# A change to a kernel

A Trainium2 kernel in raw Bass. Each change is traced through the code before it is run; then its result is given, and at the end why.

## The inputs

From the reference program:

~~~python
D_MODEL = 2048
BATCH = 1
SEQ = 256
DEPTH = 1
CHUNK = 64
Q_BLOCK = 128
ROPE_THETA = 500000.0
ROPE_FRACTION = 4
NORM_EPS = 1e-6
ATTN_HEAD_DIM = 128
ATTN_WIDTH = D_MODEL // 2
ATTN_HEADS = ATTN_WIDTH // ATTN_HEAD_DIM
ATTN_KV_HEADS = max(1, ATTN_HEADS // 4)
KV_WIDTH = ATTN_KV_HEADS * ATTN_HEAD_DIM
IDX_HEADS = 8
IDX_HEAD_DIM = 64
TOPK_MAX = 256
RWKV_HEAD_DIM = 64
RWKV_WIDTH = D_MODEL - ATTN_WIDTH
RWKV_HEADS = RWKV_WIDTH // RWKV_HEAD_DIM
DECAY_LORA = 64
ICLR_LORA = 64
GATE_LORA = 64
GN_EPS = 64e-5
MIX_WIDTH = ATTN_WIDTH + RWKV_WIDTH
D_FF = 5632
PROJ_SPLITS = (ATTN_WIDTH, KV_WIDTH, KV_WIDTH,
               IDX_HEADS * IDX_HEAD_DIM, IDX_HEAD_DIM, IDX_HEADS,
               RWKV_WIDTH, RWKV_WIDTH, RWKV_WIDTH,
               DECAY_LORA, ICLR_LORA, GATE_LORA)
PROJ_WIDTH = sum(PROJ_SPLITS)
kernel_name = 'hymba_dsa_rwkv7_macaron_block'
~~~

The reference program's inputs, by name, type and shape:

~~~text
x: float32 [1, 256, 2048]
ffn1_norm: float32 [1, 2048]
ffn1_w_gate: float32 [1, 2048, 5632]
ffn1_w_up: float32 [1, 2048, 5632]
ffn1_w_down: float32 [1, 5632, 2048]
mix_norm: float32 [1, 2048]
w_in: float32 [1, 2048, 5384]
w_out: float32 [1, 2048, 2048]
rwkv_mu_r: float32 [1, 1024]
rwkv_mu_k: float32 [1, 1024]
rwkv_mu_v: float32 [1, 1024]
rwkv_mu_w: float32 [1, 64]
rwkv_mu_a: float32 [1, 64]
rwkv_mu_g: float32 [1, 64]
rwkv_w0: float32 [1, 1024]
rwkv_w2: float32 [1, 64, 1024]
rwkv_a0: float32 [1, 1024]
rwkv_a2: float32 [1, 64, 1024]
rwkv_g2: float32 [1, 64, 1024]
rwkv_k_k: float32 [1, 1024]
rwkv_k_a: float32 [1, 1024]
rwkv_r_k: float32 [1, 16, 64]
rwkv_gn_gain: float32 [1, 1024]
rwkv_gn_bias: float32 [1, 1024]
ffn2_norm: float32 [1, 2048]
ffn2_w_gate: float32 [1, 2048, 5632]
ffn2_w_up: float32 [1, 2048, 5632]
ffn2_w_down: float32 [1, 5632, 2048]
final_norm: float32 [2048]
~~~

## The kernel

This version passes the check below. Parts that the changes do not touch are left out, as marked.

~~~python
from contextlib import ExitStack
import numpy as np
import concourse.bass as bass
from concourse import mybir
F32 = mybir.dt.float32
F32R = mybir.dt.float32r
ALU = mybir.AluOpType
ACT = mybir.ActivationFunctionType
AX = mybir.AxisListType
P = 128
D = 2048
S = 256
TB = S // P
F = 5632
COLS = 512
KD = D // P
# ... lines 17 to 19 left out
RW = 1024
NT = RW // P
SLOTS = 4
KT = 2
GD = KD // KT
GF = KF // KT
FC = F // COLS
DC = D // COLS
# ... lines 28 to 56 left out
        half = rot // 2
# ... lines 58 to 72 left out
def build(nc, a, out):
    with ExitStack() as ctx:
# ... lines 75 to 84 left out
        arena = sb("arena", [P, 11 * UNIT // 4])
        xh = sb("xh", [P, KD, S], F32R)
        xl = sb("xl", [P, KD, S], F32R)
# ... lines 88 to 92 left out
        ident = consts[:, 0:128]
# ... lines 94 to 106 left out
        rstd = ss[:, :, 2:4]
        stage = sb("stage", [P, 2, TB, COLS])
        silu, act = stage[:, 0], stage[:, 1]
# ... lines 110 to 113 left out
        def at(name, shape, where, unit=0, plus=0, dt=F32):
            return nc.alloc_sbuf_tensor_at(name, shape, dt, offset=address[where.name] + unit * UNIT + plus)
        KB = 1024
        fgain = consts[:, 768:768 + D]
        hh = at("hh", [P, KF, S], arena, dt=F32R)
        hl = at("hl", [P, KF, S], arena, plus=KF * S * 4, dt=F32R)
# ... lines 120 to 136 left out
        rows_of = at("rows_of", [P, TB, P], arena, 5, 4 * KB)
# ... lines 138 to 140 left out
        akv = at("akv", [P, TB, RW], arena, 5)
# ... lines 142 to 147 left out
        states = (at("state0", [P, NT, C], arena, 7), at("state1", [P, NT, C], arena, 7, 2 * KB))
        sa = at("sa", [P, RW], arena, 7, 4 * KB)
        hstat = at("hstat", [P, 3, S], arena, 8)
        b_tok = at("b_tok", [P, TB, RW], arena, 8)
        lora_g = at("lora_g", [P, RW], arena, 8, 4 * KB)
        nsys = at("nsys", [P, 1024], arena, 9)
        tinv = at("tinv", [P, 1024], arena, 9, 4 * KB)
        t_plain = at("t_plain", [P, 2 * RH, 32], arena, 9)
        xm = at("xm", [P, 2 * RH, 32], arena, 9, 4 * KB)
# ... lines 157 to 159 left out
        top8 = at("top8", [P, 8], arena, 10, 2 * KB)
        top = [at(f"top{i}", [P, 3 * AH], arena, 10, 2 * KB + 64 + 96 * i) for i in range(TB)]
        packed = at("packed", [P, 2, S], arena, 10, 3 * KB)
        rk = (at("rk0", [P, 4, S], arena, 10), at("rk1", [P, 4, S], stage))
        rk_hi = at("rk_hi", [P, NT, S], arena, 9, dt=F32R)
        rk_lo = (at("rk_lo0", [P, 4, S], arena, 10, dt=F32R), at("rk_lo1", [P, 4, S], stage, dt=F32R))
        lora_gs = at("lora_gs", [P, 1, S], arena, 10, 5 * KB)
        lora_wa = at("lora_wa", [P, 1, S], arena, 10, 6 * KB)
        kr = at("kr", [P, 2, S], arena, 10, 6 * KB)
# ... lines 169 to 174 stand in the diff
        att = ((at("att00", [P, 4, P], arena, 0), at("att01", [P, 4, S], arena, 0, 2 * KB)),
               (at("att10", [P, 4, P], xh), at("att11", [P, 4, S], xh, plus=2 * KB)))
        prob_t = ((at("prob_t00", [P, 1, 4, P], arena, 2), at("prob_t01", [P, 2, 4, P], arena, 2, 2 * KB)),
                  (at("prob_t10", [P, 1, 4, P], xl), at("prob_t11", [P, 2, 4, P], xl, plus=2 * KB)))
        mix_hi_at = (at("mix_hi0", [P, NT, S], arena, 5, dt=F32R), at("mix_hi1", [P, NT, S], arena, 6, dt=F32R))
        mix_lo_at = (at("mix_lo0", [P, NT, S], arena, 7, dt=F32R), at("mix_lo1", [P, NT, S], arena, 8, dt=F32R))
        xq = [(at(f"xq{c}", [P, TB, COLS], arena, (1, 3, 4)[c]), at(f"xr{c}", [P, 1024], arena, (1, 3, 4)[c], 4 * KB))
# ... lines 182 to 195 left out
        psA = pb("psA", [P, TB, COLS])
        psB = pb("psB", [P, TB, COLS])
        psT = pb("psT", [P, 2 * COLS])
        psM = pb("psM", [P, 2 * COLS])
        pA, pB = (ps[:, :, :].rearrange("p b c -> p (b c)") for ps in (psA, psB))
        pT, pM = psT[:, :], psM[:, :]
        PER = 2 * GD
        m0 = FC * PER + DC * GF
# ... lines 204 to 206 left out
        group_used = sem("group_used")
# ... lines 208 to 240 left out
        in_read = sem("in_read")
# ... lines 242 to 255 left out
        def load_group(sp, src, base, n, per, j, ncol=COLS):
# ... lines 257 to 262 left out
        def split_hi(base, n, per, j, ncol=COLS):
# ... lines 264 to 267 left out
            if not (isinstance(n, int) and g + n * per < SLOTS):
                nc.scalar.wait_ge(group_used, n * per + g - SLOTS + 1)
            nc.scalar.copy(whi[:, slot, :, 0:ncol], raw[:, slot, :, 0:ncol]).then_inc(hi_ready, 1)
        def split_lo(base, n, per, j, ncol=COLS):
# ... lines 272 to 274 left out
            if not (isinstance(n, int) and g + n * per < SLOTS):
                nc.vector.wait_ge(group_used, n * per + g - SLOTS + 1)
            nc.vector.tensor_tensor(wlo[:, slot, :, 0:ncol], raw[:, slot, :, 0:ncol],
                                    whi[:, slot, :, 0:ncol].bitcast(F32), ALU.subtract).then_inc(lo_ready, 1)
        def wait_group(base, n, per, j):
            nc.tensor.wait_ge(lo_ready, n * per + base + j + 1)
        def project_tokens(ps, h, l, base, n, per, j, k0, first, last, ncol=COLS, between=None):
            wait_group(base, n, per, j)
            slot = (base + j) % SLOTS
            for t in range(KT):
                if t and between:
                    between()
                for tb in range(TB):
                    tok = slice(tb * P, tb * P + P)
                    for p, (lhs, rhs) in enumerate(((h, whi), (h, wlo), (l, whi))):
                        mm = nc.tensor.matmul(ps[:, tb, 0:ncol], lhs[:, k0 + t, tok], rhs[:, slot, t, 0:ncol],
                                              start=(first and t == 0 and p == 0),
                                              stop=(last and t == KT - 1 and p == 2))
            mm.then_inc(group_used, 1)
# ... lines 294 to 319 left out
        def inverse_dve(f):
            nc.vector.wait_ge(root_ready, f + 1)
            nc.vector.reciprocal(rstd[:, f, :], ss[:, f, 0:2]).then_inc(norm_step, 1)
# ... lines 323 to 331 left out
        def turn_x_quads(f, c):
# ... lines 333 to 336 left out
            into = xq_tiles(f, c)[0].rearrange("p b c -> p (b c)").rearrange("p (q h m j) -> p h m q j", q=4, m=4, h=TB)
# ... lines 338 to 475 left out
        def ffn_act(f, base, first_act):
            def silu_gate(n):
                nc.scalar.wait_ge(group_used, n * PER + (base + GD))
# ... lines 479 to 517 left out
        def ffn_dve(f, base, first_dve):
            def gate_up(n):
                nc.vector.wait_ge(silu_ready, n + (f * FC + 1))
                nc.vector.wait_ge(group_used, n * PER + (base + PER))
                if not (isinstance(n, int) and n == 0 and f == 0):
                    nc.vector.wait_ge(hl_ready, n + f * FC)
                for tb in range(TB):
                    last = nc.vector.scalar_tensor_tensor(act[:, tb, :], psB[:, tb, :], rstd[:, 2 * f, tb:tb + 1],
# ... lines 526 to 532 left out
            def turned_lo(n):
                nc.vector.wait_ge(hh_ready, n + (f * FC + 1))
                for tb in range(TB):
                    last = nc.vector.tensor_tensor(turned_tokens(hl, n, tb), landed[:, tb],
# ... lines 537 to 572 left out
        def add_down(f, down, c):
            nc.vector.wait_ge(group_used, down + (c + 1) * GF)
# ... lines 575 to 585 left out
        def turn_params():
            nc.tensor.wait_ge(const_landed, 16 * (6 + len(_CHANNELS)))
            nc.tensor.transpose(psM[:, 0:P], prow[:, :], ident)
            nc.tensor.transpose(psM[:, P:P + 2], prow2[:, :], ident[0:2, 0:2]).then_inc(params_turned, 1)
# ... lines 590 to 593 left out
        def ffn_pe(f, base):
            def chunk(n, first):
                if not first:
                    nc.tensor.wait_ge(silu_ready, n + f * FC)
                for j in range(GD):
                    if first and j % 2 == 0:
# ... lines 600 to 603 left out
                        elif j == 2:
# ... lines 605 to 610 left out
                    project_tokens(psA, xh, xl, base, n, PER, j, j * KT, j == 0, j == GD - 1,
# ... lines 612 to 614 left out
                elif f == 0:
                    turn_params()
                for j in range(GD):
                    project_tokens(psB, xh, xl, base, n, PER, GD + j, j * KT, j == 0, j == GD - 1)
# ... lines 619 to 622 left out
            down = base + FC * PER
            nc.tensor.wait_ge(silu_ready, (f + 1) * FC)
            nc.tensor.wait_ge(hl_ready, (f + 1) * FC - 1)
            for c in range(DC):
# ... lines 627 to 630 left out
                for j in range(GF):
                    if c == 0 and j == (KF - 4) // KT:
                        nc.tensor.wait_ge(hl_ready, (f + 1) * FC)
                    project_tokens((psA, psB)[c % 2], hh, hl, down, 0, 0, c * GF + j, j * KT,
# ... lines 635 to 638 left out
        KI, WI, LORA = 0, 64, 72
        SMALL = LORA + 192
        NCH = 11
        in_col = [None] + [rkv_col + i * COLS for i in (2, 3, 4, 5, 0, 1)] + [AW + 2 * KVW, AW, 0, COLS]
# ... lines 643 to 648 stand in the diff
                     + [(2, 1, j) for j in (2, 3)] + [(2, 0, j) for j in range(4)]
                     + [(3, part, j) for part in (1, 0) for j in range(4)])
        out_psum = (psA, psB, psM[:, :].rearrange("p (b c) -> p b c", b=TB), psB)
        def in_rows(k0, lo, hi):
            return rows(a["w_in"], k0)[:, :, lo:hi]
        def load_small(sp):
            sp.dma_start(consts[:, P:], a["consts"][:, P:]).then_inc(tables_landed, 16)
            for j in range(GD):
                g = m0 + j
# ... lines 658 to 660 left out
                for at, lo, hi in ((KI, ki_col, rkv_col), (LORA, lora_col, lora_col + 192)):
                    sp.dma_start(raw[:, slot, :, at:at + hi - lo], in_rows(j * KT, lo, hi))\
# ... lines 663 to 666 left out
        def load_in(sp, g0, g1):
            for g in range(g0, g1):
                c, j = g // GD, g % GD
                load_group(sp, in_rows(j * KT, in_col[c], in_col[c] + COLS), m0 + c * GD, 0, 0, j)
        def load_out(sp, g0, g1):
            for g in range(g0, g1):
                if g in (24, 26):
                    xq_store(sp, 2, (24, 26).index(g))
                if g in (27, 29):
                    xq_load(sp, 2, (27, 29).index(g))
                c, part, j = out_order[g]
                load_group(sp, rows(a["w_out"], (4 * part + j) * KT)[:, :, c * COLS:(c + 1) * COLS], w0_out, 0, 0, g)
# ... lines 679 to 681 left out
        def reload_x(sp):
            sp.wait_ge(x_stored, 16 * DC)
            full(sp, "ys", NCHUNK - 1)
            for c in range(DC):
                sp.dma_start(x[:, :, c * COLS:(c + 1) * COLS], x_dram[c]).then_inc(x_back, 16)
        def load_gate(queue):
            full(queue, "st", 2)
# ... lines 689 to 698 left out
        def mix_pool(pool):
            full(pool, "kn", 0)
            stored(pool, "kn", 0)
# ... lines 702 to 705 left out
        def project_channels(ps, cts, base, n, per, j, k0, first, last):
            slot = (base + j) % SLOTS
            for i, ct in enumerate(cts):
                for t in range(KT):
                    for p, (w, h) in enumerate(((whi, xh), (wlo, xh), (whi, xl))):
                        mm = nc.tensor.matmul(ps[:, i * S:(i + 1) * S], w[:, slot, t, ct * P:(ct + 1) * P],
                                              h[:, k0 + t, :], start=(first and t == 0 and p == 0 and i % 2 == 0),
                                              stop=(last and t == KT - 1 and p == 2), skip_group_check=True)
            return mm
        def project_small_tokens(ps, at, step, col, width, base, j, k0, first, last):
            slot = (base + j) % SLOTS
            for t in range(KT):
                for tb in range(TB):
                    tok = slice(tb * P, tb * P + P)
                    for p, (h, w) in enumerate(((xh, whi), (xh, wlo), (xl, whi))):
                        mm = nc.tensor.matmul(ps[:, at + tb * step:at + tb * step + width], h[:, k0 + t, tok],
                                              w[:, slot, t, col:col + width],
                                              start=(first and t == 0 and p == 0 and tb == 0),
                                              stop=(last and t == KT - 1 and p == 2), skip_group_check=True)
            return mm
        def win_small():
            for j in range(GD):
# ... lines 728 to 731 left out
                project_tokens(psA, xh, xl, m0, 0, 0, j, j * KT, j == 0, j == GD - 1, SMALL)
        def spread_scale():
            T.wait_ge(rows_ready, 3)
            ps = fill("scale", 0)
            for tb in range(TB):
                mm = T.matmul(ps[:, tb * P:(tb + 1) * P], rows_of[:, tb, :], ident, start=True, stop=True)
            filled(mm)
        def turn_small():
            T.wait_ge(in_read, 1)
            ps = fill("small", 0)
            for i, (lo, n) in enumerate(((0, P), (P, P), (2 * P, 64))):
                for tb in range(TB):
                    mm = T.transpose(ps[0:n, i * S + tb * P:i * S + tb * P + P], small_tok[:, tb, lo:lo + n], ident)
            filled(mm)
        def small_act():
            ps = full(A, "small", 0)
            A.copy(lora_wa[:, 0, :], ps[:, S:2 * S])
            A.copy(lora_gs[0:64, 0, :], ps[0:64, 2 * S:3 * S])
            aread(A.copy(qi[:, 4, :], ps[:, 0:S]), "small", 0)
        def win_groups(g0, g1):
            for g in range(g0, g1):
                c, j = g // GD, g % GD
                base = m0 + c * GD
                if c >= 2 and j == 0:
                    nc.tensor.wait_ge(in_read, c - 1)
                wait_group(base, 0, 0, j)
# ... lines 758 to 763 stand in the diff
                mm.then_inc(group_used, 1)
        def turned(ps, i):
            return ps[32 * i:32 * i + 32, :].rearrange("p (a j) -> p j a", j=32)
        def tiles(ps):
            return ps[:, :].rearrange("p (t s) -> p t s", s=S)
        def small_out():
            nc.scalar.wait_ge(group_used, m0 + GD)
            rstd_ready(nc.scalar, 1)
            nc.scalar.wait_ge(rows_ready, 1)
            for tb in range(TB):
                row = rstd[:, 1, tb:tb + 1]
                nc.scalar.activation(small_tok[:, tb, 0:64], psA[:, tb, KI:KI + 64], ACT.Copy, scale=row)
                nc.scalar.activation(small_tok[:, tb, 64:128], psA[:, tb, KI:KI + 64], ACT.Copy, scale=row)
                nc.scalar.activation(small_tok[:, tb, 128:320], psA[:, tb, LORA:LORA + 192], ACT.Copy, scale=row)
                last = nc.scalar.activation(widx[:, tb, :], psA[:, tb, WI:WI + IDX_HEADS], ACT.Copy,
                                            scale=widx_scale[:, tb:tb + 1])
            last.then_inc(in_read, 1)
# ... lines 781 to 793 stand in the diff
        def values_out():
            ps = (pA, pB)[KV_COL % 2]
            A.wait_ge(group_used, m0 + (KV_COL + 1) * GD)
            A.wait_ge(in_read, KV_COL)
            for tb in range(TB):
                if tb == TB - 1:
                    need(A, "kr_out")
                last = A.activation(vals[:, tb, :], tiles(ps)[:, 2 + tb, :], ACT.Copy, scale=rstd[:, 1, tb:tb + 1])
            last.then_inc(in_read, 1)
        def index_out():
            A.wait_ge(group_used, m0 + 8 * GD)
            A.wait_ge(in_read, 7)
            full(A, "bonus", 1)
            A.copy(qi[:, 0:4, :], tiles(pB)).then_inc(in_read, 1)
        def q_out(c):
            half = c - KV_COL - 1
            ps = (pA, pB)[c % 2]
            A.wait_ge(group_used, m0 + (c + 1) * GD)
            A.wait_ge(in_read, c)
            if half == 0:
                need(A, "k_roped")
                full(A, "m2", 0)
            for h in range(4):
                last = A.copy(packed[32 * h:32 * h + 32, 0, :], tiles(ps)[0:32, h, :])
            done(last, f"q_packed{half}")
            A.copy(q[:, 4 * half:4 * half + 4, :], tiles(ps)).then_inc(in_read, 1)
        def q_back(half):
            need(A, f"q{half}_roped")
            A.wait_ge(in_read, KV_COL + 2 + half)
            for h in range(4):
                last = A.copy(q[0:32, 4 * half + h, :], packed[32 * h:32 * h + 32, 0, :])
# ... lines 825 to 834 stand in the diff
                  ("ys", 2, T_), ("idx", 0, M_), ("ys", 3, T_), ("idx", 1, T_), ("idx", 2, M_), ("idx", 3, T_), ("mean", 0, M_),
                  ("mean", 1, T_), ("var", 0, M_), ("vb", 0, M_), ("vb", 1, T_), ("g", 0, M_),
                  ("g", 1, M_), ("qk", 0, T_), ("qk", 1, T_), ("pt", 0, M_), ("pt", 1, T_), ("qk", 2, M_), ("pv", 0, T_),
                  ("qk", 3, M_), ("pt", 2, T_), ("pt", 3, M_), ("pv", 1, T_)]
        pair = {(name, i): ps for name, i, ps in rounds}
        number = {(name, i): n for n, (name, i, ps) in enumerate(rounds)}
        before = {name: sum(pair[other] == pair[name] and number[other] < number[name] for other in number)
                  for name in number}
        def fill(name, i):
            if before[name, i]:
                nc.tensor.wait_ge(round_read[pair[name, i]], before[name, i])
            return PAIRS[pair[name, i]]
        def filled(mm):
            mm.then_inc(round_full, 1)
        def full(eng, name, i):
            eng.wait_ge(round_full, number[name, i] + 1)
            return PAIRS[pair[name, i]]
        def read(ins, name, i):
            ins.then_inc(round_read[pair[name, i]], 1)
        def stored(eng, name, i):
            eng.wait_ge(round_read[pair[name, i]], before[name, i] + 1)
        steps = {name: sem("done_" + name) for name in (
            "temp_zero", "shift1", "shift2", "shift3", "shift4", "shift5", "shift6", "k0", "k1", "v0", "v1", "r0", "r1",
# ... lines 858 to 874 left out
        def need(eng, name):
            eng.wait_ge(steps[name], 1)
# ... lines 877 to 881 left out
        V, A, T = nc.vector, nc.scalar, nc.tensor
# ... lines 883 to 887 left out
        def vread(ins, name, i):
            read(ins, name, i)
            stored(nc.vector, name, i)
# ... lines 891 to 893 left out
        def aread(ins, name, i):
            read(ins, name, i)
            stored(nc.scalar, name, i)
# ... lines 897 to 976 left out
        def shares_act(gr, tb):
            n = 2 * gr + tb
            need(A, f"recip{n}")
            for h in range(4):
                g = 2 * AH + 4 * gr + h
                last = A.activation(att[gr][tb][:, h, :], att[gr][tb][:, h, :], ACT.Copy, scale=top[tb][:, g:g + 1])
            done(last, f"shares{n}")
        def turned_probabilities_act(gr, tb):
            n = 2 * gr + tb
            ps = full(A, "pt", n)
# ... lines 987 to 992 left out
        def attended_hi(gr):
            full(A, "pv", gr)
            adone(A.copy(by_block(mix_hi_at[0][:, 4 * gr:4 * gr + 4, :]), attended(gr)), f"att_hi{gr}")
        def attended_lo(gr):
# ... lines 997 to 999 left out
            vread(step, "pv", gr)
        def logits_pe(gr, tb):
            nk = (tb + 1) * P
            ps = fill("qk", 2 * gr + tb)
# ... lines 1004 to 1006 left out
            filled(mm)
        def turn_probabilities_pe(gr, tb):
            n = 2 * gr + tb
            need(T, f"shares{n}")
            ps = fill("pt", n)
            for i in range(1 + tb):
                for h in range(4):
                    at = (4 * i + h) * P
                    mm = T.transpose(ps[:, at:at + P], att[gr][tb][:, h, i * P:(i + 1) * P], ident)
            filled(mm)
        def attend_pe(gr):
            ps = fill("pv", gr)
            for tb in range(TB):
                stored(T, "pt", 2 * gr + tb)
# ... lines 1021 to 1024 left out
            filled(mm)
        def col(name, t):
            c = 3 * KD + NT * _CHANNELS.index("rwkv_" + name) + t
            return pcol[:, c:c + 1]
        def cols(name):
            c = 3 * KD + NT * _CHANNELS.index("rwkv_" + name)
# ... lines 1031 to 1033 left out
        def lerp(arr, t0, n, tag, mus, rows_=P):
# ... lines 1035 to 1038 left out
            for t in range(n):
                last = V.scalar_tensor_tensor(part[:, t, :], diff[:, t, :], mus(t0 + t), part[:, t, :],
                                              ALU.mult, ALU.add)
            vdone(last, tag)
        def shifted(c):
            arr, name = ((k, "k"), (v, "v"), (r, "r"))[(c - 1) // 2]
            return arr, name, 4 * ((c - 1) % 2)
# ... lines 1046 to 1052 stand in the diff
        def lerp_dve(c):
            arr, name, t0 = shifted(c)
            need(V, f"shift{c}")
            m = NT * ("r", "k", "v").index(name) + t0
            for t in range(4):
                last = V.scalar_tensor_tensor(arr[:, t0 + t, :], arr[:, t0 + t, :], mu1[:, m + t:m + t + 1],
                                              temp[:, t, :], ALU.mult, ALU.add)
            vdone(last, f"{name}{(c - 1) % 2}")
        def mask_dve(name, i, dst, m):
            ps = full(V, name, i)
            vread(tt(dst[:, RH * i:RH * i + RH, :], ps[:, :].rearrange("p (j a) -> p j a", a=C),
                     mask2[:, m * C:(m + 1) * C].unsqueeze(1).to_broadcast([P, RH, C]), ALU.mult), name, i)
        def turn_system():
            for i in range(2):
                stored(V, "b0", i)
# ... lines 1068 to 1099 left out
        def scan_sa(c):
            half, blk = c % 2, c // 2
            hp = slice(64 * half, 64 * half + 64)
            ps = full(V, "sa", c)
            vread(tt(sa[hp, :], sa0[hp, blk, :], ps[hp, :], ALU.add), "sa", c)
        def scan_state(c):
            ps = full(V, "st", c)
# ... lines 1107 to 1109 left out
            if c == 0:
                vread(tt(new[:, :, :], s3, ends, ALU.mult), "st", 0)
            else:
                vread(tt(new[:, :, :], old[:, :, :], s3, ALU.add), "st", c)
                vdone(tt(new[:, :, :], new[:, :, :], ends, ALU.mult), f"state{c}")
        def scan_y(c):
# ... lines 1116 to 1118 left out
            vread(tt(yc, yc, ps[:, 0:COLS].rearrange("p (t s) -> p t s", s=C), ALU.add), "ys", c)
        def win_dve():
            def splits(g0, g1):
                for g in range(g0, g1):
                    split_lo(m0, 0, 0, g, SMALL if g < GD else COLS)
            splits(GD + 1, 14)
            stored(V, "small", 0)
            lerp(lora_wa, 0, 1, "lora_wa", lambda t: pcol2[:, 0:1])
            lerp(lora_gs, 0, 1, "lora_g", lambda t: pcol2[0:64, 1:2], 64)
            vdone(V.memset(temp[:, 0:4, 0:1], 0.0), "temp_zero")
            vdone(V.tensor_scalar(mu1[:, :], pcol[:, 3 * KD:3 * KD + 3 * NT], -1.0, 1.0, ALU.mult, ALU.add), "mu1")
# ... lines 1130 to 1138 stand in the diff
                    last = V.tensor_tensor_scan(lsum[:, t, :], keep, sw[:, t, :], 0.0, ALU.mult, ALU.add)
# ... lines 1140 to 1145 stand in the diff
            for t in range(NT):
                last = V.tensor_scalar(kmul[:, t, :], iclr[:, t, :], col("k_a", t), ka1[:, t:t + 1],
                                       ALU.mult, ALU.add)
            vdone(last, "kmul")
            splits(24, 27)
            in_out(2)
# ... lines 1152 to 1154 left out
            lerp_dve(2)
# ... lines 1156 to 1160 left out
            ps = full(V, "kn", 0)
            vread(V.tensor_scalar(hstat[:, 0, :], ps[:, 0:S], 1e-24, None, ALU.max), "kn", 0)
# ... lines 1163 to 1168 left out
            for i in range(2):
                ps = full(V, "kb", i)
                vread(V.scalar_tensor_tensor(kk[:, 4 * i:4 * i + 4, :], kk[:, 4 * i:4 * i + 4, :], -1.0, tiles(ps),
                                             ALU.mult, ALU.mult), "kb", i)
# ... lines 1173 to 1177 left out
            in_out(3)
            splits(38, 40)
            lerp_dve(3)
            splits(40, 42)
            turn_system()
            splits(42, 43)
# ... lines 1184 to 1192 stand in the diff
            splits(46, 47)
            substitute(3, 5)
            splits(47, 48)
            substitute(5, 7)
            splits(48, 49)
            substitute(7, 9)
            splits(49, 50)
            substitute(9, 11)
# ... lines 1201 to 1207 stand in the diff
            splits(53, 54)
            substitute(16, 18)
            splits(54, 55)
            substitute(18, 20)
# ... lines 1212 to 1217 stand in the diff
            turn_plain()
            splits(58, 59)
            turn_diagonal()
            in_out(6)
            splits(59, 60)
            lerp_dve(5)
            splits(60, 61)
            lerp_dve(6)
# ... lines 1226 to 1228 left out
            for t in range(NT):
                last = V.scalar_tensor_tensor(rk[t // 4][:, t % 4, :], r[:, t, :], col("r_k", t), k[:, t, :],
# ... lines 1231 to 1253 left out
            V.wait_ge(in_read, 8)
# ... lines 1255 to 1263 left out
            vdone(V.scalar_tensor_tensor(center[:, :], same_head, -1.0 / C, ident, ALU.mult, ALU.add), "center")
# ... lines 1265 to 1326 left out
        def win_act():
            def splits(g0, g1):
                for g in range(g0, g1):
                    split_hi(m0, 0, 0, g, SMALL if g < GD else COLS)
            def A_scale():
                ps = full(A, "scale", 0)
                aread(A.copy(token_scale[:, :], ps[:, 0:S]), "scale", 0)
            def sigmoids(name, dst, bias, i):
                ps = full(A, name, i)
                for t in range(4):
                    last = A.activation(dst[:, 4 * i + t, :], tiles(ps)[:, t, :], ACT.Sigmoid,
                                        bias=col(bias, 4 * i + t))
                aread(last, name, i)
            def kk_scaled(out, t0, t1, func):
                for t in range(t0, t1):
                    last = A.activation(out[:, t, :], k[:, t, :], func, scale=col("k_k", t))
# ... lines 1343 to 1350 left out
            adone(A.activation(lora_wa[0:64, 0, :], lora_wa[0:64, 0, :], ACT.Tanh), "tanh")
            need(A, "lora_g")
            A.activation(lora_gs[64:P, 0, :], lora_gs[0:64, 0, :], ACT.Sigmoid)
            adone(A.activation(lora_gs[0:64, 0, :], lora_gs[0:64, 0, :], ACT.Sigmoid), "gsig")
# ... lines 1355 to 1366 stand in the diff
            splits(24, 25)
            need(A, "k0")
            kk_scaled(ksq, 0, 4, ACT.Square)
            splits(25, 28)
            shift_act(2)
            kk_scaled(kk, 0, 4, ACT.Copy)
            splits(28, 29)
            need(A, "k1")
            adone(kk_scaled(ksq, 4, 8, ACT.Square), "kk_sq")
            adone(kk_scaled(kk, 4, 8, ACT.Copy), "kk_raw")
# ... lines 1377 to 1405 stand in the diff
                rows_ = slice(64 * i + 32, 64 * i + 64)
                last = A.copy(xm[rows_, :, :], ps[rows_, :].rearrange("p (j s) -> p j s", s=32))
            aread(last, "m1", 0)
            splits(60, 61)
            need(A, "r0")
            shift_act(6)
            copy_tokens("kt", k_tok, 0)
            splits(61, 63)
            ps = full(A, "m2", 0)
# ... lines 1415 to 1417 left out
            aread(last, "m2", 0)
            copy_tokens("kt", k_tok, 1)
# ... lines 1420 to 1424 left out
            for i in range(2):
                copy_tokens("sa0", sa0, i)
            splits(66, 67)
            for i in range(2):
                copy_tokens("gt", gt, i)
# ... lines 1430 to 1432 left out
            for i in range(2):
                stored(A, "bonus", i)
# ... lines 1435 to 1454 left out
            for i in range(2):
                ps = full(A, "mean", i)
                last = A.activation(ysq[:, 4 * i:4 * i + 4, :], tiles(ps), ACT.Square)
            done(last, "y_sq")
            for i in range(2):
                ps = full(A, "mean", i)
                for t in range(4):
                    last = A.activation(y[:, 4 * i + t, :], tiles(ps)[:, t, :], ACT.Copy, scale=col("gn_gain", 4 * i + t))
                aread(last, "mean", i)
            splits(81, 83)
            stored(A, "var", 0)
# ... lines 1466 to 1501 left out
        def copy_tokens(name, dst, i):
            ps = full(A, name, i)
            aread(A.copy(dst[:, i, :], ps[:, :]), name, i)
        def turned_in_place(name, dst):
            full(A, name, 1)
            for i in range(2):
                copy_tokens(name, dst, i)
# ... lines 1509 to 1664 left out
        def scan_sa_pe(c):
# ... lines 1666 to 1668 left out
            if c == 1:
                stored(T, "st", 0)
            else:
                need(T, f"state{c - 1}")
            ps = fill("sa", c)
# ... lines 1674 to 1677 left out
            filled(mm)
        def scan_state_pe(c):
            half, blk = c % 2, c // 2
            hs = slice(64 * half, 64 * half + 64)
            if c:
                stored(T, "sa", c)
            ps = fill("st", c)
            for t in range(NT):
                for par in range(2):
                    jj = par * NT + t
                    T.matmul(ps[64 * par:64 * par + 64, t * C:(t + 1) * C], b_tok[hs, blk, hcol(jj)],
# ... lines 1689 to 1693 left out
            filled(mm)
        def scan_y_pe(c):
            half, blk = c % 2, c // 2
            hs = slice(64 * half, 64 * half + 64)
            if c:
                stored(T, "sa", c)
            ps = fill("ys", c)
# ... lines 1701 to 1714 left out
            filled(mm)
        def win_pe():
            win_small()
            win_groups(GD, GD + 2)
            spread_scale()
            win_groups(GD + 2, 12)
            turn_small()
            win_groups(12, 15)
            T.wait_ge(lora_landed, 32)
            need(T, "tanh")
# ... lines 1725 to 1747 stand in the diff
            for i in range(2):
                stored(T, "vt", i)
                stored(T, "k0", i)
# ... lines 1751 to 1757 stand in the diff
            win_groups(58, 59)
            combine_second()
            win_groups(59, 60)
            turn_tokens("kt", lambda t, i: k[:, t, i * P:(i + 1) * P], (1,))
            win_groups(60, 62)
            stored(T, "m2", 0)
            for i in range(2):
                stored(T, "akv", i)
                stored(T, "at", i)
            by_chunk("sa0", lambda hs, b, jj: tt_all[hs, b * RH + jj, :], lambda hs, b, jj: akv[hs, b, jj * C:(jj + 1) * C])
            win_groups(62, 63)
            state_maps()
            win_groups(63, 64)
            for i in range(2):
                stored(T, "bt", i)
                stored(T, "kt", i)
                stored(T, "sa0", i)
            scan_state_pe(0)
            bonus_pe(0)
            win_groups(64, 65)
            for i in range(2):
                stored(T, "gt", i)
            scan_sa_pe(1)
            bonus_pe(1)
            win_groups(65, 66)
            need(T, "r_dec")
            systems("b1", iclr, r, (0,))
            win_groups(66, 67)
            scan_state_pe(1)
            systems("b1", iclr, r, (1,))
            win_groups(67, 68)
            scan_sa_pe(2)
            systems("k1", k, r, (0,))
            win_groups(68, 69)
            systems("k1", k, r, (1,))
            win_groups(69, 70)
            for i in range(2):
                stored(T, "b1", i)
                stored(T, "k1", i)
            scan_y_pe(0)
            win_groups(70, 71)
            scan_y_pe(1)
            scan_state_pe(2)
            win_groups(71, 72)
            scan_sa_pe(3)
            win_groups(72, 73)
            scan_y_pe(2)
            win_groups(73, 74)
# ... lines 1806 to 1808 left out
            win_groups(74, 75)
            index_pe(1)
            index_pe(2)
            win_groups(75, 76)
            index_pe(3)
            win_groups(76, 77)
            for c in range(NCHUNK):
                stored(T, "ys", c)
# ... lines 1817 to 1819 left out
            win_groups(77, 79)
# ... lines 1821 to 1840 left out
        def out_pe():
            for g in range(DC * GD):
                if g == 0:
                    need(T, "mix_lo0")
                    T.wait_ge(in_read, NCH - 1)
# ... lines 1846 to 1849 left out
                if g == 4:
                    T.wait_ge(in_read, NCH)
# ... lines 1852 to 1881 left out
        def out_dve():
            def add(c):
                V.wait_ge(group_used, w0_out + (16, 18, 24, 32)[c])
# ... lines 1885 to 1914 left out
        def mix_dve():
# ... lines 1916 to 1929 left out
            V.tensor_scalar(att_scale[:, :], rstd[:, 1, :], ATT_SCALE, None, ALU.mult).then_inc(rows_ready, 1)
            V.tensor_copy(rows_of[:, :, :], rstd[:, 1, :].unsqueeze(2).to_broadcast([P, TB, P])).then_inc(rows_ready, 1)
# ... lines 1932 to 1941 left out
        def _(sp):
# ... lines 1943 to 1951 left out
            for n, (scaled, c) in enumerate(((scaled_dve, 0), (scaled_act, 1), (scaled_dve, 3), (scaled_act, 2))):
                for tb in range(TB):
                    sp.wait_ge(scaled, TB * (n // 2) + tb + 1)
# ... lines 1955 to 1971 left out
        def _(act):
# ... lines 1973 to 2007 left out
            for c in (1, 2):
                act.wait_ge(gained, c + 1)
                for tb in range(TB):
                    xc = x[:, tb, c * COLS:(c + 1) * COLS]
                    nc.scalar.activation(xc, xc, ACT.Copy, scale=rstd[:, 3, tb:tb + 1]).then_inc(scaled_act, 1)
        @block.vector
        def _(dve):
# ... lines 2015 to 2043 left out
            nc.vector.wait_ge(group_used, base2 + FC * PER + DC * GF)
            for tb in range(TB):
                xc = x[:, tb, (DC - 1) * COLS:DC * COLS]
                nc.vector.scalar_tensor_tensor(xc, psB[:, tb, :], 0.5, xc, ALU.mult, ALU.add).then_inc(half_added, 1)
# ... lines 2048 to 2061 left out
        def _(pe):
            pe.wait_ge(first_landed, 32)
            turn_x(0, 0)
            nc.tensor.transpose(psM[:, 0:KD], prow[0:KD, :], ident[0:KD, 0:KD]).then_inc(params_turned, 1)
# ... lines 2066 to 2094 left out
~~~

## The check

Each version is built for the chip and then run in the instruction-level simulator with its race detector on. The run must end, and the outputs must be finite and agree with the reference within bounds. A version can fail by a data race, a semaphore race, a deadlock, NaN or inf, wrong values, a read of memory that it has not written, or a refusal by the build. The simulator fills memory that was never written with NaN and refuses most reads of bytes that still belong to an earlier tile.

## Change 1, to the kernel above

~~~diff
--- before.py
+++ after.py
@@ -169,6 +169,7 @@
         subst = at("subst", [P, 1024], stage)
         vals = at("vals", [P, TB, S], stage)
         qi = at("qi", [P, 5, S], stage, plus=2 * KB)
+        tokens = at("tokens", [P, TB, COLS], stage, plus=4 * KB)
         center = at("center", [P, P], stage, plus=7 * KB)
         bx0 = at("bx0", [P, 2 * RH, C], x)
         relu = at("relu", [P, 2, 4, S], arena, 2)
@@ -643,6 +644,7 @@
         m0 = FFN_GROUPS
         w0_out = m0 + NCH * GD
         KV_COL = 8
+        BY_TOKENS = (1, 3, 4, 5)
         out_order = ([(1, 1, j) for j in range(4)] + [(0, 1, j) for j in range(4)]
                      + [(c, 0, j) for c in (0, 1) for j in (0, 1)] + [(2, 1, j) for j in (0, 1)]
                      + [(c, 0, j) for c in (0, 1) for j in (2, 3)]
@@ -758,6 +760,9 @@
                 if c == KV_COL:
                     project_small_tokens(pA, 2 * S, S, 2 * P, 2 * P, base, j, j * KT, j == 0, j == GD - 1)
                     mm = project_channels(pA, (0, 1), base, 0, 0, j, j * KT, j == 0, j == GD - 1)
+                elif c in BY_TOKENS:
+                    project_tokens((psA, psB)[c % 2], xh, xl, base, 0, 0, j, j * KT, j == 0, j == GD - 1)
+                    continue
                 else:
                     mm = project_channels((pA, pB)[c % 2], range(4), base, 0, 0, j, j * KT,
                                           j == 0, j == GD - 1)
@@ -781,13 +786,31 @@
         def scaled(out, tiles_):
             n = out.shape[1]
             return tt(out, tiles_, token_scale[:, :].unsqueeze(1).to_broadcast([P, n, S]), ALU.mult)
+        def tokens_out(c):
+            A.wait_ge(group_used, m0 + (c + 1) * GD)
+            A.wait_ge(in_read, c)
+            if c != BY_TOKENS[0]:
+                full(A, "in", BY_TOKENS[BY_TOKENS.index(c) - 1])
+            for tb in range(TB):
+                last = A.activation(tokens[:, tb, :], (psA, psB)[c % 2][:, tb, :], ACT.Copy, scale=rstd[:, 1, tb:tb + 1])
+            last.then_inc(in_read, 1)
+        def turn_in(c):
+            T.wait_ge(in_read, c + 1)
+            ps = fill("in", c)
+            for i in range(4):
+                for tb in range(TB):
+                    mm = T.transpose(ps[:, i * S + tb * P:i * S + tb * P + P], tokens[:, tb, i * P:(i + 1) * P], ident)
+            filled(mm)
         def in_out(c):
+            half = 4 * ((c - 1) % 2)
+            into = (k, v, r)[(c - 1) // 2][:, half:half + 4, :]
+            if c in BY_TOKENS:
+                vread(V.tensor_copy(into, tiles(full(V, "in", c))), "in", c)
+                return
             ps = (pA, pB)[c % 2]
             nc.vector.wait_ge(group_used, m0 + (c + 1) * GD)
-            if c == 1:
-                stored(nc.vector, "scale", 0)
-            half = 4 * ((c - 1) % 2)
-            scaled((k, v, r)[(c - 1) // 2][:, half:half + 4, :], tiles(ps)).then_inc(in_read, 1)
+            stored(nc.vector, "scale", 0)
+            scaled(into, tiles(ps)).then_inc(in_read, 1)
         def keys_out():
             nc.vector.wait_ge(group_used, m0 + (KV_COL + 1) * GD)
             vdone(scaled(kr[:, :, :], tiles((pA, pB)[KV_COL % 2])[:, 0:2, :]), "kr_out")
@@ -825,10 +848,10 @@
             adone(last, f"q_back{half}")
         PAIRS = (pA, pB, pT, pM)
         T_, M_ = 2, 3
-        rounds = [("scale", 0, T_), ("small", 0, M_), ("z", 0, T_), ("za", 0, M_), ("z", 1, T_), ("za", 1, M_),
-                  ("kn", 0, T_), ("kb", 0, M_), ("kb", 1, T_), ("b0", 0, M_), ("b0", 1, T_), ("k0", 0, T_),
-                  ("k0", 1, M_), ("at", 0, T_), ("at", 1, M_), ("vt", 0, T_), ("vt", 1, M_), ("akv", 0, T_), ("akv", 1, M_),
-                  ("bt", 0, T_), ("bt", 1, M_), ("m1", 0, T_), ("kt", 0, M_), ("m2", 0, T_),
+        rounds = [("scale", 0, T_), ("small", 0, M_), ("z", 0, T_), ("za", 0, M_), ("z", 1, T_), ("za", 1, M_), ("in", 1, T_),
+                  ("kn", 0, T_), ("kb", 0, M_), ("kb", 1, T_), ("in", 3, T_), ("b0", 0, M_), ("b0", 1, T_), ("k0", 0, T_),
+                  ("k0", 1, M_), ("in", 4, M_), ("at", 0, T_), ("at", 1, M_), ("vt", 0, T_), ("vt", 1, M_), ("akv", 0, T_), ("akv", 1, M_),
+                  ("bt", 0, T_), ("bt", 1, M_), ("in", 5, M_), ("m1", 0, T_), ("kt", 0, M_), ("m2", 0, T_),
                   ("kt", 1, M_), ("sa0", 0, T_), ("sa0", 1, M_), ("gt", 0, T_), ("gt", 1, M_), ("st", 0, T_),
                   ("bonus", 0, M_), ("sa", 1, T_), ("bonus", 1, M_), ("b1", 0, M_), ("st", 1, T_), ("b1", 1, M_),
                   ("sa", 2, T_), ("k1", 0, M_), ("k1", 1, M_), ("ys", 0, T_), ("ys", 1, M_), ("st", 2, T_), ("sa", 3, T_),
@@ -1046,7 +1069,10 @@
         def shift_act(c):
             arr, name, t0 = shifted(c)
             need(A, ("temp_zero", "k0", "k1", "v0", "v1", "r0")[c - 1])
-            A.wait_ge(in_read, c + 1)
+            if c in BY_TOKENS:
+                stored(A, "in", c)
+            else:
+                A.wait_ge(in_read, c + 1)
             for t in range(4):
                 last = A.activation(temp[:, t, 1:S], arr[:, t0 + t, 0:S - 1], ACT.Copy, scale=col("mu_" + name, t0 + t))
             done(last, f"shift{c}")
@@ -1130,9 +1156,8 @@
             vdone(V.tensor_scalar(ka1[:, :], cols("k_a"), -1.0, 1.0, ALU.mult, ALU.add), "ka1")
             splits(14, 19)
             V.wait_ge(tables_landed, 16)
+            splits(19, 21)
             in_out(1)
-            splits(19, 21)
-            lerp_dve(1)
             for i in range(2):
                 stored(V, "z", i)
                 for t in range(4 * i, 4 * i + 4):
@@ -1140,6 +1165,7 @@
                 if i:
                     vdone(last, "lsum")
                 splits(21 + i, 22 + i)
+            lerp_dve(1)
             splits(23, 24)
             for i in range(2):
                 stored(V, "za", i)
@@ -1184,9 +1210,9 @@
             mask_dve("k0", 0, kx0, 0)
             mask_dve("k0", 1, kx0, 0)
             splits(43, 44)
-            in_out(4)
             substitute(0, 1)
             splits(44, 45)
+            in_out(4)
             substitute(1, 3)
             splits(45, 46)
             lerp_dve(4)
@@ -1201,7 +1227,6 @@
             splits(50, 51)
             substitute(11, 13)
             splits(51, 52)
-            in_out(5)
             substitute(13, 14)
             splits(52, 53)
             substitute(14, 16)
@@ -1212,6 +1237,7 @@
             splits(55, 56)
             substitute(20, 23)
             splits(56, 57)
+            in_out(5)
             substitute(23, 26)
             splits(57, 58)
             substitute(26, 31)
@@ -1355,12 +1381,14 @@
             splits(16, 18)
             sigmoids("z", sw, "w0", 0)
             sigmoids("za", iclr, "a0", 0)
-            splits(18, 20)
+            splits(18, 19)
+            tokens_out(1)
+            splits(19, 20)
             sigmoids("z", sw, "w0", 1)
             sigmoids("za", iclr, "a0", 1)
-            splits(20, 21)
+            splits(20, 22)
             shift_act(1)
-            splits(21, 24)
+            splits(22, 24)
             need(A, "lsum")
             adone(A.activation(pdec[:, :, :], lsum[:, :, :], ACT.Exp, scale=-DECAY), "p")
             adone(A.activation(pinv[:, :, :], lsum[:, :, :], ACT.Exp, scale=DECAY), "pinv")
@@ -1377,29 +1405,34 @@
             splits(29, 33)
             stored(A, "kn", 0)
             adone(A.activation(hstat[:, 1, :], hstat[:, 0, :], ACT.Sqrt), "kk_root")
-            splits(33, 39)
+            splits(33, 35)
+            tokens_out(3)
+            splits(35, 39)
             shift_act(3)
             splits(39, 40)
             A.wait_ge(x_stored, 16 * DC)
             for i in range(2):
                 ps = full(A, "b0", i)
                 aread(A.copy(bx0[:, RH * i:RH * i + RH, :], ps[:, :].rearrange("p (j a) -> p j a", a=C)), "b0", i)
-            splits(40, 45)
+            splits(40, 43)
+            tokens_out(4)
+            splits(43, 45)
             shift_act(4)
             splits(45, 46)
             turned_in_place("at", a_tok)
             splits(46, 51)
             for i in range(2):
                 copy_tokens("vt", v_tok, i)
-            splits(51, 53)
-            need(A, "v1")
-            shift_act(5)
-            splits(53, 54)
+            tokens_out(5)
+            splits(51, 54)
             turned_in_place("akv", akv)
             splits(54, 56)
             for i in range(2):
                 copy_tokens("bt", b_tok, i)
-            splits(56, 60)
+            splits(56, 58)
+            need(A, "v1")
+            shift_act(5)
+            splits(58, 60)
             need(A, "tt_diag")
             ps = full(A, "m1", 0)
             for i in range(2):
@@ -1725,23 +1758,29 @@
             decay_and_rate(0)
             win_groups(15, 17)
             decay_and_rate(1)
-            win_groups(17, 28)
+            win_groups(17, 18)
+            turn_in(1)
+            win_groups(18, 28)
             T.wait_ge(tables_landed, 16)
             need(T, "kk_sq")
             head_sums("kn", ksq)
             win_groups(28, 32)
             need(T, "kk_inv")
             spread("kb", hstat)
-            win_groups(32, 36)
+            win_groups(32, 34)
+            turn_in(3)
+            win_groups(34, 36)
             need(T, "b_dec")
             need(T, "a_dec")
             systems("b0", iclr, kk)
             win_groups(36, 39)
             need(T, "k_dec")
             systems("k0", k, kk)
-            win_groups(39, 42)
+            win_groups(39, 41)
+            turn_in(4)
+            win_groups(41, 43)
             turn_tokens("at", lambda t, i: kk[:, t, i * P:(i + 1) * P])
-            win_groups(42, 47)
+            win_groups(43, 47)
             need(T, "v1")
             turn_tokens("vt", lambda t, i: v[:, t, i * P:(i + 1) * P])
             win_groups(47, 50)
@@ -1751,7 +1790,9 @@
             by_chunk("akv", lambda hs, b, jj: kx0[hs, b * RH + jj, :], lambda hs, b, jj: v_tok[hs, b, hcol(jj)])
             win_groups(50, 52)
             turn_tokens("bt", lambda t, i: iclr[:, t, i * P:(i + 1) * P])
-            win_groups(52, 57)
+            win_groups(52, 54)
+            turn_in(5)
+            win_groups(54, 57)
             combine_first()
             win_groups(57, 58)
             turn_tokens("kt", lambda t, i: k[:, t, i * P:(i + 1) * P], (0,))
~~~

### Trace

1. Hunks in order.
 - New `tokens`, `[P, TB, COLS]` F32, at `stage` + 4 KB.
 - `BY_TOKENS = (1, 3, 4, 5)`.
 - `win_groups` projects those chunks token-major with `project_tokens` into psA/psB.
 - New `tokens_out` (ScalarE, PSUM to `tokens`, increments `in_read`) and `turn_in` (PE transposes into a round pair). `in_out` copies the pair to k/v/r for these chunks, and the `c == 1` guard on the "scale" wait goes.
 - Rounds `("in",1,T_)`, `("in",3,T_)`, `("in",4,M_)`, `("in",5,M_)` are added.
 - `shift_act` waits `stored(A, "in", c)` for these chunks.
 - DVE order: `in_out(1)`, `lerp_dve(1)`, `in_out(4)` and `in_out(5)` move later.
 - ACT order: `tokens_out` calls are inserted, splits regrouped, `shift_act(5)` moved.
 - PE order: `turn_in` calls are inserted, and "at" moves from after group 41 to after group 42.

2. Bytes of `tokens`. `stage` is `[P, 2, TB, COLS]`, 8192 B per partition. `tokens` takes 2*512*4 = 4096 B, bytes 4096..8191, so it fits.
 Neighbours: `subst` 0..4095, `vals` 0..2047, `rk1` and `rk_lo1` 0..4095. None overlap.
 `center` is at 7168..7679. It is written after `V.wait_ge(in_read, 8)`, when the last `turn_in` is long past (`in_read` 8 needs chunk 7), so it closes.
 `qi` is `[P, 5, S]` at +2 KB: planes of 1024 B, with plane i at 2048 + 1024*i. Planes 0..3 cover 2048..6143 and plane 4 covers 6144..7167. `tokens[:, 1, 0:256]` is exactly 6144..7167. Question: is plane 4 live while `tokens` is used?

3. Writers of `qi`. `small_act` ends with `aread(A.copy(qi[:, 4, :], ps[:, 0:S]), "small", 0)`. Its source is the transposed first 128 columns of `small_tok`, which `small_out` filled twice from `psA[:, tb, KI:KI + 64]`, the index key.
 `index_out` does `A.copy(qi[:, 0:4, :], tiles(pB))`: planes 0..3 only. No printed line rewrites plane 4.
 The `small_act` call is in left-out lines. Its position is fixed by dependence: it writes `lora_wa`, DVE lerps that after `stored(V, "small", 0)`, ACT then does the Tanh ("tanh"), PE waits `need(T, "tanh")` before `decay_and_rate(0)`, and ACT reads z 0 before `tokens_out(1)`. So plane 4 is written before the first `tokens_out`.
 `tokens_out(1)`, with tb = 1, then writes 512 columns over 6144..8191. The calls for 3, 4 and 5 do so again. The key plane ends up holding rstd-scaled projection columns 0..255 of chunk 5, token block 1.

4. Who reads plane 4 later? The index matmuls stand in `index_pe`, called after groups 73 to 75; its body is left out. The index query reaches planes 0..3 only with `index_out` at `m0 + 8 * GD`, 64 groups, so query-key products cannot come before that. Before the change bytes 4096..8191 had no printed user between `small_act` and `index_out`, which fits a key parked there. An early move of the key elsewhere would have to be in unseen lines; nothing printed names such a destination.

5. Would the clobber be a race? The plane 4 copy and `tokens_out` are both on ACT. `small_act` ends in `aread`, whose `stored(nc.scalar, ...)` waits for the copy's completion, so write-write is ordered. PE reads `tokens` in `turn_in(c)` after `T.wait_ge(in_read, c + 1)`, and the next `tokens_out` waits `full(A, "in", previous)`, on the last transpose. PE matmuls complete in program order, by the Trainium skill's TensorE page. Index reads come after `in_read` has passed chunk 7. The overwrite is ordered and finite, hence silent.

6. `in_read` values. `small_out` gives 1, `tokens_out(1)` 2, `in_out(2)` 3, `tokens_out(3)` waits 3 and gives 4, `tokens_out(4)` 5, `tokens_out(5)` 6, `in_out(6)` 7. Can DVE's increments overtake? `in_out(2)` needs 24 groups, but PE passes `turn_in(1)` (`in_read` >= 2) after group 17. `in_out(6)` needs 56, and PE passes `turn_in(5)` (>= 6) after group 53. Order holds. PE's `wait_ge(in_read, c - 1)` at chunk 3 needs 2, chunk 5 needs 4, chunk 7 needs 6: psB has been read each time. Chunk 6 needs 5, and psA has been read.

7. Round order against PE order: za 1, in 1, kn; kb 1, in 3, b0; k0 1, in 4, at; bt 1, in 5, m1. This matches the PE listing. `number` and `before` are computed from the list.

8. Deadlock by the four-slot ring: split g needs g-3 groups used.
 - in 1: PE has used 18. ACT needs 16 for `tokens_out(1)`, then splits 19, reads z 1 and frees T. Split 21 needs 18: met. DVE splits 19..20 need 17, then `in_out(1)`.
 - in 3: PE has 34. ACT split 34 needs 31. b0 1 on T waits for `in_out(3)`, and DVE's splits up to 37 need 34, with 36 used by then.
 - in 4: PE has 41. ACT split 42 needs 39, and DVE reads k0 1 after split 42. DVE split 44 needs 41: met, before `in_out(4)` frees M for at 1.
 - in 5: ACT needs 48 used; PE reaches 50 with hi 49 from `splits(46, 51)`. PE stops at 54 for bt 1, read after ACT split 55 (needs 52). DVE split 56 needs 53 and ACT split 57 needs 54, both met before `in_out(5)` and `shift_act(5)`.
 No cycle appears.

9. Values on the new path. `project_tokens` gives tokens on partitions. Each `psA[:, tb]` is one 2 KB bank with its own `start`, and `group_used` is incremented inside before `continue`: one increment per group. The scale `rstd[:, 1, tb:tb + 1]` is per token. `turn_in` places channel block i and token block tb at `i * S + tb * P`, matching `tiles`. F32 operands with F32 `ident` are as in `turn_small`. Vector reads one PSUM tensor, so it is legal. k/v/r are correct.

10. `temp` reuse: `shift_act(5)` needs "v1" and `lerp_dve(5)` comes after split 60, needing "shift5", set after ACT split 57. `lerp_dve(1)` needs "shift1", issued before ACT's wait for "lsum". Closed.

11. Weighing. Ordering, banks and ring slots hold. The certain finding is the overlap of `tokens[:, 1, 0:256]` with live `qi[:, 4, :]`. The index scores should be formed with wrong keys, so the selection and the attention output should come out finite and wrong. A race would need an early unseen reader of plane 4; a pass would need an unseen early copy of it, or a selection that does not matter.

Verdict before the run: it gives wrong values (chance of passing: 8 in 100).

### Result

The version read memory that it had not written, or went out of bounds.

~~~text
RuntimeError: Attempt to read data for sbuf tensor qi_106 (id: 78) accessed memory that's potentially conflicting with
  - tokens_107 (line 115, 
~~~

## Trying a fix

Steps 2, 3 and 11 found this fault. The message names `qi_106` as the tensor read and `tokens_107` as the conflicting one, which fits plane 4 at stage bytes 6144 to 7167 under `tokens[:, 1, 0:256]`. The message is cut after "line 115".

~~~diff
--- before.py
+++ after.py
@@ -878,4 +878,5 @@
             eng.wait_ge(round_read[pair[name, i]], before[name, i] + 1)
         steps = {name: sem("done_" + name) for name in (
+            "key_parked",
             "temp_zero", "shift1", "shift2", "shift3", "shift4", "shift5", "shift6", "k0", "k1", "v0", "v1", "r0", "r1",
             "lora_wa", "lora_g", "tanh", "gsig", "kk_raw", "kk_sq", "kk_root", "kk_inv",
@@ -1383,4 +1384,6 @@
             sigmoids("za", iclr, "a0", 0)
             splits(18, 19)
+            full(A, "za", 1)
+            adone(A.copy(lora_wa[:, 0, :], qi[:, 4, :]), "key_parked")
             tokens_out(1)
             splits(19, 20)
@@ -1433,4 +1436,5 @@
             need(A, "v1")
             shift_act(5)
+            A.copy(qi[:, 4, :], lora_wa[:, 0, :])
             splits(58, 60)
             need(A, "tt_diag")
~~~

The key leaves before the first `tokens` write and returns after `stored(A, "in", 5)`, hence after the last transpose. `lora_wa` is likely dead once "za" 1 is full, and `kr` takes its bytes only after group 72. That wait needs PE through group 16, and ScalarE has split group 18, so no cycle forms. The risk is an unseen tensor over `lora_wa`, or a later fault hidden by this one. Chance of passing: 75 in 100.

The patched version passed the check.

The pass confirms that the key plane can be parked and restored with `tokens` left in place, and that the added order brings no deadlock. This cures the fault; the patched version was not run on a chip. The price is that `tokens_out(1)` now also waits for "za" 1, and two copies and one semaphore are added. That `lora_wa` stays free meanwhile rested on left-out lines.

## Why change 1 failed

The rule that decides the case is the check's own: most reads of bytes that belong to another tile are refused. Each tensor placed by `at(...)` counts as a tile of its own, and waits between the accesses do not give bytes back to an earlier one. Before the change, the printed tensors that share `stage` with plane 4 left its bytes alone between `small_act` and the index products: `subst`, `vals`, `rk1` and `rk_lo1` end at or below byte 4095, and `center` starts at 7168.

A chip would be harmed too (not run): by the code, projection columns replace the index key before it is used.

The trace in hindsight. Steps 2 to 4 reached the cause. The classification went wrong in step 5, "The overwrite is ordered and finite, hence silent", and step 11 carried it on to "come out finite and wrong".

That assumed the simulator would hand over whatever the bytes hold and leave the comparison to find the error. The stated check says that it "refuses most reads of bytes that still belong to an earlier tile". It stops at that read, before any output is compared. Ordering, which step 5 argued for, speaks against a race but does not restore ownership.

The forecast should therefore have been a refused read of memory, not wrong values. The ring and `in_read` counts in steps 6 and 8 hold on a recount, and the patched version, which keeps the rounds and the group counts, passed. Step 10 misplaces `lerp_dve(5)`: it stands after `splits(59, 60)` and before `splits(60, 61)`, so it follows split 59, not split 60. It still needs "shift5", so the verdict does not turn on this.

To carry over. When a new buffer is placed by address over a live one, check every part of the old buffer that the new one overwrites for a rewrite under its own name before its next read. If such a part is read without that rewrite, this check refuses most such reads before any wrong value can be compared, even where all accesses are ordered.
